# A change to a kernel

A Trainium2 kernel in raw Bass. Each change is traced through the code before it is run; then its result is given, and at the end why.

## The inputs

From the reference program:

~~~python
D_MODEL = 1024
BATCH = 1
SEQ = 256
DEPTH = 2
CHUNK = 64
N_MIXERS = 2
POOL_WINDOWS = (2, 4, 8, 16)
POOL_GROUPS = len(POOL_WINDOWS)
POOL_GW = D_MODEL // POOL_GROUPS
N_HEADS = 16
HEAD_DIM = D_MODEL // N_HEADS
LEFT_CHUNKS = 8
BAND_CHUNKS = LEFT_CHUNKS + 1
BAND = BAND_CHUNKS * CHUNK
REL_CLIP = 256
D_FF = 2816
CONV_W = 3
N_A = (DEPTH + 1) // 2
N_B = DEPTH // 2
EPS = 1e-6
DEPTH_2 = 1
RET_HEADS = 8
RET_DK = 64
RET_DV = 128
RET_CHUNK = 128
ROPE_BASE = 10000.0
SB_HEADS = 8
SB_DH = 64
SB_BLOCK = 128
PEER_HEADS = 8
N_KEYS = 128
N_EXPERTS = N_KEYS * N_KEYS
PEER_TOPK = 16
PEER_DKEY = 256
PEER_CHUNK = 128
RET_QK = RET_HEADS * RET_DK
RET_V = RET_HEADS * RET_DV
SB_W = SB_HEADS * SB_DH
IN_SIZES = (RET_QK, RET_QK, RET_V, RET_V, SB_W, SB_W, SB_W, D_MODEL, D_MODEL)
IN_WIDTH = sum(IN_SIZES)
_drawn_inputs = setup_inputs
def setup_inputs(seed=0):
    out = dict(first_inputs(seed))
    for name, value in second_inputs(seed + 1).items():
        if name != "x":
            out[name + "_2"] = value
    return out
def setup_inputs(seed=0):
    import zlib
    import numpy as np
    out = dict(_drawn_inputs(seed))
    spreads = {}
    factors = {'attn_q_norm': 8.0,
     'attn_k_norm': 8.0,
     'attn_rel_bias': 3.495,
     'ffn_conv_b': 3.16,
     'norm_attn_2': 3.824,
     'ret_q_norm_2': 7.126,
     'ret_k_norm_2': 7.228,
     'ret_group_norm_2': 20.917,
     'sb_q_norm_2': 32.76,
     'sb_k_norm_2': 30.467,
     'norm_ffn_2': 28.128}
    for name, (base, spread) in spreads.items():
        noise = np.random.default_rng([zlib.crc32(name.encode()), seed]).standard_normal(out[name].shape)
        drawn = base * np.exp(spread * noise) if base else spread * noise
        out[name] = __import__('jax').numpy.asarray(drawn.astype(out[name].dtype))
    for name, factor in factors.items():
        out[name] = (out[name] * factor).astype(out[name].dtype)
    return out
~~~

## The kernel

This version passes the check below. Parts that the changes do not touch are left out, as marked.

~~~python
import math
from contextlib import ExitStack
import numpy as np
import concourse.bass as bass
from concourse import mybir
F = mybir.dt.float32
R = mybir.dt.float32r
U32 = mybir.dt.uint32
B16 = mybir.dt.bfloat16
ALU = mybir.AluOpType
ACT = mybir.ActivationFunctionType
AX = mybir.AxisListType.X
T = 256
D = 1024
KD = D // 128
# ... lines 16 to 18 left out
NRAW = 4
NSPLIT = 3
BLK = 1024
# ... lines 22 to 39 left out
def _order():
# ... lines 41 to 57 left out
    for half in range(2):
        for name in ("rv", "rqk"):
            names.extend((name, 4 * half + k) for k in range(4))
# ... lines 61 to 64 left out
    for m in range(1, 7):
        names.append(("rbr", m))
        if m < 6:
            names.append(("wout", m - 1))
    names.extend([("rbr", 7), ("wout", 5), ("wout", 6), ("wout", 7)])
    names.extend(("pq", k) for k in range(16))
    names.extend(("u", k) for k in range(128))
    names.extend(("w", k) for k in range(128))
    return names
ORDER = _order()
N_BLOCKS = len(ORDER)
AT = {name: b for b, name in enumerate(ORDER)}
ENTRY = [0, AT["gate0", 0], AT["qk", 8], AT["gate1", 0], AT["sqk", 0], AT["pq", 0]]
GAIN = ["mix_norm0", "ffn_norm0", "mix_norm1", "ffn_norm1", "norm_attn_2", "norm_ffn_2"]
SECOND = [b + 1 for b in ENTRY[1:]]
OWN = {b + i: i for b in ENTRY[1:] for i in range(2)}
_ring = [b for b in range(N_BLOCKS) if b not in OWN]
RING = {b: q % NSPLIT for q, b in enumerate(_ring)}
AFTER = {b: _ring[q - NSPLIT] if q >= NSPLIT else None for q, b in enumerate(_ring)}
AFTER.update((ENTRY[r] + i, ENTRY[r - 1] + i if r > 1 else None) for r in range(1, 6) for i in range(2))
ATT, MIX, PQ, UP, WP = AT["qk", 8], AT["sqk", 0], AT["pq", 0], AT["u", 0], AT["w", 0]
NQUAD = T // 4
ROUTED = 39
QUAD = [ROUTED + 11 * i // 8 for i in range(NQUAD)]
QUAD_AT = {c: i for i, c in enumerate(QUAD)}
def low_on_pool(b):
    return PQ + 5 <= b < UP + ROUTED + 2 and b != UP + 1
DIRECT = {UP + 20, UP + 22, UP + 35, UP + 37}
LOW = []
_made = [0, 0]
for _b in range(N_BLOCKS):
    _made[low_on_pool(_b)] += _b not in DIRECT
    LOW.append((low_on_pool(_b), _made[low_on_pool(_b)]))
# ... lines 98 to 104 stand in the diff
    _made[high_on_pool(_b)] += _b not in DIRECT
    HIGH.append((high_on_pool(_b), _made[high_on_pool(_b)]))
NAT_BANK = [(4, 5), (6, 7), (4, 5), (6, 7), (4, 5), (6, 7), (4, 5), (4, 5)]
NAT_LAST = [3, 7, 11, 15, 3, 7, 19, 27]
NTR_BANK = [(0, 1), (2, 3), (0, 1), (6, 7), (0, 1), (2, 3), (4, 5), (2, 3)]
SCALED = {0: 0, 2: 1, 4: 2, 5: 3}
SPREAD = {1: 0, 3: 1, 4: 2, 5: 3}
SCO_BANK = (2, 3)
PTR_BANK = (0, 1)
PV_BANK = [4, 5, 2, 3]
Z_BANK = [(0, 1), (2, 3)] * 2
SCO_SLOT = {10: 0, 11: 1, 13: 2, 14: 3, 19: 4, 20: 5, 22: 6, 23: 7}
PV_SLOT = {20: 0, 21: 1, 24: 2, 26: 3}
VT_SLOT = {21: 0, 22: 1, 25: 2, 27: 3}
STICK_SLOT = {12: (0, 1), 20: (2, 3)}
RETENTION = 31
GATED_SLOT = {42: 0, 44: 1, 49: 2, 54: 3}
RBR_SLOT = {57: 0, 58: 1, 60: 2, 62: 3, 64: 4, 66: 5, 68: 6, 69: 7}
EXP_SLOT = {20: 0, 36: 1}
def tokens_before(c):
    return 4 * meets_before(c)
def tmg_of(c):
    return sum(tokens_before(k) > 0 for k in range(c))
def meets_before(c):
    return sum(at + 2 <= c for at in QUAD)
def mixer_bank(i):
    return (6, 4, 5)[i % 3]
def made_at(b, end):
    return {end - 3: (b + 2, b + 3), end - 2: (b + 3, b + 4)}.get(b, (b + 2,))
def c128(i):
    return slice(128 * i, 128 * i + 128)
def head_rows(a):
    return slice(64 * a, 64 * a + 64)
# ... lines 138 to 144 left out
def build(nc, wall, par, con, xt, rel, keys, out):
    ctx = ExitStack()
    with ctx:
        def sb(name, shape, dt=F, where=None):
            return (where or ctx).enter_context(nc.sbuf_tensor(name, shape, dt))
        def sem(name):
            return ctx.enter_context(nc.semaphore(name))
        XT = sb("XT", [128, KD, T])
        HH, HL = sb("HH", [128, KD, T], R), sb("HL", [128, KD, T], R)
        RAW = sb("RAW", [128, NRAW, BLK])
        WH, WL = sb("WH", [128, NSPLIT, BLK], R), sb("WL", [128, NSPLIT, BLK], R)
        PAR, COM = sb("PAR", [128, NPAR]), sb("COM", [128, NCOMMON])
        NHALF, ONEC, WARM = sb("NHALF", [128, 2, 8]), sb("ONEC", [128, 1]), sb("WARM", [128, 1])
        RN = sb("RN", [128, T])
        SM = [sb(f"SM{i}", [128, 2]) for i in range(3)]
        bank = [ctx.enter_context(nc.psum_tensor(f"ps{i}", [128, 512], F)) for i in range(8)]
# ... lines 161 to 219 left out
        MROT = GB[:, :, :].rearrange("p k t -> p (k t)").rearrange("p (g t c) -> p g t c", g=2, t=2)
        IOTA, STARTS, FIFTEEN = ROUTE[:, 0:128], ROUTE[:, 128:144], ROUTE[:, 144:145].bitcast(U32)
        BIG3 = BIG[:, :].rearrange("p (c t) -> p c t", t=T)
        XO = XT[:, :, :].rearrange("p k t -> p (k t)").rearrange("p (b c) -> p b c", b=4)
        XB = XT[:, :, :].rearrange("p k t -> p (k t)").bitcast(B16)
        ONEH = XB.rearrange("p (s a w i t) -> p s a w i t", s=2, a=4, w=2, t=2)
        OH2 = OH2[:, :, :].rearrange("p s (w i t) -> p s w i t", w=2, t=2)
        top = 128 * T
        def scratch(m, n):
            nonlocal top
            top -= m * n
            return BIG[:, top:top + m * n].rearrange("p (m n) -> p m n", n=n)
        KEY, QT = scratch(2, 128), scratch(16, T)
        SC = [scratch(16, 128), scratch(16, 128)]
        I1F, I2F, GT = (scratch(8, 16) for _ in range(3))
        S2 = scratch(1, 256)[:, 0, :]
        TV = [scratch(16, 16), scratch(16, 16)]
        TI = [scratch(16, 16).bitcast(U32), scratch(16, 16).bitcast(U32)]
        CV = scratch(8, 16)
        CI, AB = scratch(8, 16).bitcast(U32), scratch(8, 16).bitcast(U32)
        AF, BF, DIF, IF = scratch(8, 16), scratch(8, 16), scratch(8, 16), scratch(16, 16)
        CAND, OH = [scratch(8, NCAND) for _ in range(2)], scratch(1, 2048)[:, 0, :]
        SMX = scratch(1, 8)[:, 0, :]
        OH4 = OH.rearrange("p (h a b) -> p h a b", h=8, a=16)
        assert top // T > ROUTED
        d_x = [sem(f"d_x{i}") for i in range(4)]
        d_raw = [sem(f"d_raw{i}") for i in range(NRAW)]
        d_rel = [sem(f"d_rel{i}") for i in range(4)]
        d_dec = [sem(f"d_dec{i}") for i in range(4)]
        d_par, d_con, d_win, d_mid, d_iota, d_key, d_out = (sem(n) for n in (
            "d_par", "d_con", "d_win", "d_mid", "d_iota", "d_key", "d_out"))
        s_blk, s_hi, s_hip, s_lo, s_lop = (sem(n) for n in ("s_blk", "s_hi", "s_hip", "s_lo", "s_lop"))
# ... lines 252 to 257 stand in the diff
            "s_ev", "s_evn", "s_hsum", "s_hms", "s_hpow", "s_hinv", "s_htr", "s_hrt", "s_hsel", "s_hfin"))
        s_em, s_nsq, s_nq, s_nred, s_nms, s_npw, s_niv, s_nsc, s_nt, s_nev = (sem(n) for n in (
            "s_em", "s_nsq", "s_nq", "s_nred", "s_nms", "s_npw", "s_niv", "s_nsc", "s_nt", "s_nev"))
        s_mb, s_sco, s_bia, s_max, s_neg, s_exp, s_rec, s_ptr, s_pt, s_pv, s_an, s_at, s_ah, s_al = (sem(n) for n in (
            "s_mb", "s_sco", "s_bia", "s_max", "s_neg", "s_exp", "s_rec", "s_ptr", "s_pt", "s_pv", "s_an", "s_at", "s_ah",
            "s_al"))
        s_z, s_zc, s_zb, s_zx, s_zl, s_zn, s_zs, s_zt, s_za, s_ze, s_zv, s_sbh, s_sbl = (sem(n) for n in (
            "s_z", "s_zc", "s_zb", "s_zx", "s_zl", "s_zn", "s_zs", "s_zt", "s_za", "s_ze", "s_zv", "s_sbh", "s_sbl"))
        s_tab, s_rc, s_rs, s_rr, s_u1, s_ud, s_u2, s_uy, s_u3, s_uc, s_uq, s_ug, s_rth, s_rtl = (sem(n) for n in (
            "s_tab", "s_rc", "s_rs", "s_rr", "s_u1", "s_ud", "s_u2", "s_uy", "s_u3", "s_uc", "s_uq", "s_ug", "s_rth", "s_rtl"))
        s_rgs, s_gas, s_gbs, s_sbm, s_rp = (sem(n) for n in ("s_rgs", "s_gas", "s_gbs", "s_sbm", "s_rp"))
        s_xin, s_xn, s_qt, s_pqk, s_scm, s_sc, s_route, s_gt, s_rtr = (sem(n) for n in (
            "s_xin", "s_xn", "s_qt", "s_pqk", "s_scm", "s_sc", "s_route", "s_gt", "s_rtr"))
        s_cand = sem("s_cand")
        s_oh, s_pd, s_pp, s_bt, s_mm, s_mc, s_gel, s_tmg, s_xo = (sem(n) for n in (
            "s_oh", "s_pd", "s_pp", "s_bt", "s_mm", "s_mc", "s_gel", "s_tmg", "s_xo"))
        def halves(b):
            if b in OWN:
                return EH[:, OWN[b], :], EL[:, OWN[b], :]
            return WH[:, RING[b], :], WL[:, RING[b], :]
        def wait_place(eng, b):
            if AFTER[b] is not None:
                eng.wait_ge(s_blk, AFTER[b] + 1)
        def wait_low(eng, b):
            if b in DIRECT:
                eng.wait_ge(s_blk, b + 1)
                return
            pool_made, n = LOW[b]
            eng.wait_ge(s_lop if pool_made else s_lo, n)
        def low(eng, b):
            pool_made, n = HIGH[b]
            eng.wait_ge(s_hip if pool_made else s_hi, n)
            wh, wl = halves(b)
            ins = eng.tensor_tensor(wl, RAW[:, b % NRAW, :], wh.bitcast(F), ALU.subtract)
            ins.then_inc(s_lop if LOW[b][0] else s_lo, 1)
        def sync_program(sp):
            sp.dma_start(PAR[:, :], par).then_inc(d_par, 16)
# ... lines 295 to 306 stand in the diff
                if ATT + 7 <= b < ATT + 23 and (b - ATT - 7) % 4 == 0:
                    g = (b - ATT - 7) // 4
                    sp.dma_start(B[:, 4 * g:4 * g + 4, :], rel[:, 4 * g:4 * g + 4, :]).then_inc(d_rel[g], 16)
                if b == MIX + 5:
                    sp.wait_ge(s_x, 32)
                    for name, t in (("mask", MASK), ("tri", TRI), ("ones", ONES), ("cen", CEN)):
                        sp.dma_start(t[:, :], con_at(name)).then_inc(d_mid, 16)
                    for name, t in (("cos", CS), ("sin", SN)):
                        sp.dma_start(t[:, :, :], con_at(name).rearrange("p (t d) -> p t d", t=2)).then_inc(d_mid, 16)
                    sp.dma_start(SEL1[:, :], con_at("sel1", 8)[:, 0:256]).then_inc(d_mid, 16)
                if MIX + 14 <= b < MIX + 22 and (b - MIX) % 2 == 0:
                    m = (b - MIX - 14) // 2
                    o = CCOL["decay"][0] + 768 * m
                    sp.dma_start(DEC[:, 2 * m:2 * m + 2, :], con[:, o:o + 768].rearrange("p (h c) -> p h c", h=2)).then_inc(d_dec[m], 16)
                if b == PQ + 6:
                    sp.wait_ge(s_n1, 6)
                    sp.dma_start(ROUTE[:, :], con_at("route")).then_inc(d_iota, 16)
                    sp.dma_start(KEY, keys).then_inc(d_key, 16)
            for s in range(NRAW):
                sp.wait_ge(d_raw[s], 16 * len(range(s, N_BLOCKS, NRAW)))
            for k in range(4):
                sp.wait_ge(s_xo, k + 1)
                sp.dma_start(out[k // 2, :, 512 * (k % 2):512 * (k % 2) + 512], XO[:, k, :]).then_inc(d_out, 16)
            sp.wait_ge(d_out, 64)
        def pool_program(pool):
            def power(r):
                pool.wait_ge(s_ms, r + 1)
                pool.tensor_tensor(SM[0][:, :], SM[1][:, :], NHALF[:, 0, 0:2], ALU.pow).then_inc(s_pw, 1)
            def group_power(g):
                pool.wait_ge(s_nms, g + 1)
                pool.tensor_tensor(NR[0][:, g], NR[1][:, g], NHALF[:, :, :], ALU.pow).then_inc(s_npw, 1)
            def low_if_mine(b):
                if low_on_pool(b) and b not in DIRECT:
                    low(pool, b)
            def high(b):
                pool.wait_ge(d_raw[b % NRAW], 16 * (b // NRAW + 1))
                wait_place(pool, b)
                pool.tensor_copy(halves(b)[0], RAW[:, b % NRAW, :]).then_inc(s_hip, 1)
            def second(r):
                high(ENTRY[r] + 1)
            pool.memset(NHALF[:, :, :], -0.5).then_inc(s_const, 1)
            pool.memset(ONEC[:, :], 1.0).then_inc(s_const, 1)
# ... lines 349 to 357 stand in the diff
                    q = JF * l + j
                    pool.wait_ge(s_silu, q + 1)
                    pool.tensor_tensor(FS[:, j % 2, :], FS[:, j % 2, :], RN[:, :], ALU.mult).then_inc(s_srn, 1)
            ffn(0)
            second(2)
            for n in range(3, 31):
                if n in (5, 9, 13, 17):
                    group_power(n // 4 - 1)
                if n == 10:
                    power(2)
                for b in made_at(ATT + n, ENTRY[3]):
                    if high_on_pool(b):
                        high(b)
            power(3)
            ffn(1)
            second(4)
            for n in range(3, 71):
                if n in (5, 8, 28):
                    group_power({5: 4, 8: 5, 28: 7}[n])
                if n == 9:
                    power(4)
                for b in made_at(MIX + n, ENTRY[5]):
                    if high_on_pool(b):
                        high(b)
                for m in range(4):
                    if n - RETENTION - 5 * m == 5:
                        pool.wait_ge(s_hms, m + 1)
                        pool.tensor_tensor(MS[m % 2][0][:, :, :], MS[m % 2][1][:, :, :], NHALF[:, :, 0:2],
                                           ALU.pow).then_inc(s_hpow, 1)
            power(5)
            def candidates(t_):
                tv = TV[t_].rearrange("p (h s) k -> p h s k", s=2)
                pool.wait_ge(s_route, KEYS_DONE[t_])
# ... lines 391 to 397 left out
            for b in range(PQ + 3, WP):
                if b - UP in CAND_SLOT:
                    candidates(CAND_SLOT[b - UP])
                low_if_mine(b + 2)
                if high_on_pool(b + 2):
                    high(b + 2)
        def scalar_program(act):
            def high(b):
                act.wait_ge(d_raw[b % NRAW], 16 * (b // NRAW + 1))
                wait_place(act, b)
                act.activation(halves(b)[0], RAW[:, b % NRAW, :], ACT.Copy).then_inc(s_hi, 1)
            def enter(r):
                b0 = ENTRY[r]
                def square(m):
                    act.activation(SQN[:, m, :], XT[:, m, :], ACT.Square).then_inc(s_sq, 1)
                if r:
                    act.wait_ge(s_n1, r)
                for m in range(KD):
                    if r in (2, 4) and m == 4:
                        high(b0 + 2)
                    if r == 0:
                        act.wait_ge(d_x[m // 2], 16)
                    else:
                        act.wait_ge(s_x, 8 * r - 8 + m + 1)
                    act.activation(HH[:, m, :], XT[:, m, :], ACT.Identity, scale=par_col(GAIN[r], m)).then_inc(s_hh, 1)
                    if r not in (2, 4) and m in (1, 3, 5):
                        square(m // 2)
                if r in (2, 4):
                    high(b0 + 3)
                    for m in range(KD):
                        square(m)
                        if m == 3:
                            high(b0 + 4)
                    return
                for m in range(3, KD):
                    square(m)
                if r:
                    high(b0 + 3)
# ... lines 436 to 448 stand in the diff
                    high(2)
            high(4)
            act.wait_ge(s_iv, 4)
            for k in range(4):
                act.wait_ge(s_blk, k // 2 + 1)
                act.activation(ZN[:, k % 2, 512 * (k // 2):512 * (k // 2) + 512], bank[k][:, :], ACT.Copy,
                               scale=SM[0][:, k % 2:k % 2 + 1]).then_inc(s_pn, 1)
            enter(1)
            def ffn(l):
                def conv_now(j):
                    act.wait_ge(s_v0, JF * l + j + 1)
                    act.activation(FC[:, j % 2, :], FG[:, j % 2, :], ACT.Identity, bias=par_col(f"conv_b{l}", j),
                                   scale=par_col(f"conv{l}", 44 + j)).then_inc(s_a1, 1)
                def silu(j):
                    act.wait_ge(s_cv, JF * l + j + 1)
                    act.activation(FS[:, j % 2, :], FC[:, j % 2, :], ACT.Silu).then_inc(s_silu, 1)
                def product_high(j):
                    if j >= 3:
                        act.wait_ge(s_blk, AT[f"out{l}", j - 3] + 1)
                    act.wait_ge(s_v3, JF * l + j + 1)
                    act.activation(FH[:, j % 3, :], FP[:, j % 2, :], ACT.Copy).then_inc(s_gh, 1)
                conv_now(0)
                silu(0)
                high(ENTRY[1 + 2 * l] + 5)
                conv_now(1)
                product_high(0)
                for j in range(1, JF - 1):
                    if j > 1:
                        high(AT[f"val{l}", j] + 2)
                    high(AT[f"gate{l}", j + 1] + 2)
                    silu(j)
                    high(AT[f"gate{l}", j + 1] + 3)
# ... lines 481 to 483 left out
                high(AT[f"out{l}", JF - 1])
                product_high(JF - 1)
                high(AT[f"out{l}", JF - 1] + 1)
            def natural(dst, c, two, b):
                act.wait_ge(s_blk, b + 1)
                for t_ in range(2):
                    act.activation(dst[:, t_, 512 * c:512 * c + 512], bank[two[t_]][:, :], ACT.Identity,
# ... lines 491 to 493 left out
            def group_squares(g, squares):
                act.wait_ge(s_blk, (ATT if g < 4 else MIX) + NAT_LAST[g] + 1)
# ... lines 496 to 527 left out
            for n in range(3, 31):
# ... lines 529 to 531 left out
                if n == 20:
                    natural(VN, 0, (4, 5), ATT + 19)
                if n == 24:
                    natural(VN, 1, (6, 7), ATT + 23)
# ... lines 536 to 539 left out
                for b in made_at(ATT + n, ENTRY[3]):
                    if not high_on_pool(b):
                        high(b)
                if n in (8, 16):
                    act.wait_ge(s_blk, ATT + NAT_LAST[n // 4 - 1] + 1)
# ... lines 545 to 563 left out
            def stick_softplus(two):
# ... lines 565 to 567 left out
                for m in two:
                    act.wait_ge(s_zx, m + 1)
                    act.activation(LS[:, m % 2, :], LS[:, m % 2, :], ACT.Ln, bias=ONEC[:, :]).then_inc(s_zl, 1)
# ... lines 571 to 592 left out
            for n in range(3, 71):
# ... lines 594 to 598 left out
                if n == 12:
                    act.wait_ge(s_iv, 20)
                    natural(SV, 0, (4, 5), MIX + 11)
                if n in (16, 24):
                    natural(RV, n // 24, (6, 7), MIX + n - 1)
# ... lines 604 to 607 left out
                for b in made_at(MIX + n, ENTRY[5]):
                    if not high_on_pool(b):
                        high(b)
# ... lines 611 to 647 left out
            def scores_copied(q4):
                act.wait_ge(s_iv, 24)
                for t_ in range(2):
                    act.wait_ge(s_scm, 2 * q4 + t_ + 1)
                    act.activation(SC[t_][:, 4 * q4:4 * q4 + 4, :],
                                   bank[7 - t_][:, :].rearrange("p (a b) -> p a b", b=128), ACT.Identity,
# ... lines 654 to 657 left out
            def gelu(c):
                n = tokens_before(c)
                act.wait_ge(s_blk, UP + c + 1)
# ... lines 661 to 684 left out
            for l in range(3, 16):
                query(l - 1)
                high(PQ + l + 2)
                if l in (5, 9, 13):
                    scores_copied(l // 4 - 1)
            for m in range(KD):
# ... lines 691 to 695 left out
                act.activation(HH[:, m, :], XT[:, m, :], ACT.Copy).then_inc(s_hh, 1)
            query(15)
            high(UP + 2)
            for c in range(128):
                if c:
# ... lines 701 to 703 left out
                    if not high_on_pool(UP + c + 2) and UP + c + 2 not in DIRECT:
                        high(UP + c + 2)
# ... lines 706 to 712 left out
            def activations_high(c):
                if c >= 2:
                    act.wait_ge(s_blk, WP + c - 1)
# ... lines 716 to 718 left out
            for c in range(127):
                activations_high(c + 1)
                if WP + c + 2 < N_BLOCKS:
                    high(WP + c + 2)
        def tensor_program(pe):
            def mm(o, l, r, start, stop):
                return pe.matmul(o, l, r, start=start, stop=stop, skip_group_check=True)
            def mm3(o, lh, ll, rh, rl, start, stop):
                mm(o, lh, rh, start, False)
                mm(o, lh, rl, False, False)
                return mm(o, ll, rh, False, stop)
            def project(b, o, hi, lo, nk=KD, base=0, per_k=None, done_k=None):
                wh, wl = halves(b)
                for k in range(nk):
                    if per_k is not None:
                        pe.wait_ge(s_hl, per_k + k + 1)
# ... lines 735 to 742 left out
            def direct(b, o):
                pe.wait_ge(d_raw[b % NRAW], 16 * (b // NRAW + 1))
                for k in range(KD):
                    ins = mm(o, RAW[:, b % NRAW, c128(k)], XT[:, k, :], k == 0, k == KD - 1)
                ins.then_inc(s_blk, 1)
            def accumulate(b, hi, lo, first=False, free=None, at=0):
                wait_low(pe, b)
                wh, wl = halves(b)
                for m in range(KD):
                    if free is not None and m % 2 == 0:
                        free(m // 2)
                    ins = mm3(acc(m, at), wh[:, c128(m)], wl[:, c128(m)], hi, lo, first and m % 2 == 0, False)
                ins.then_inc(s_blk, 1)
            def accumulate_last(b, ops, made, first=0):
                wait_low(pe, b)
                pe.wait_ge(*made[0])
                for i, m0, n in ((0, 0, 4), (1, 0, 2), (0, 4, 2), (1, 2, 2), (0, 6, 2), (1, 4, 2), (1, 6, 2)):
                    wh, wl = halves(b + i)
                    if i and m0 == 0:
                        wait_low(pe, b + 1)
                        pe.wait_ge(*made[1])
                    for m in range(m0, m0 + n):
                        ins = mm3(acc(m, first), wh[:, c128(m)], wl[:, c128(m)], *ops[i], False, i == 1)
                    if m == 7:
                        ins.then_inc(s_blk, 1)
                    elif i:
                        ins.then_inc(s_acc, 1)
            def natural(b, kb, two, per_k=None):
                wait_low(pe, b)
                wh, wl = halves(b)
                for k2 in range(2):
                    if per_k is not None:
                        pe.wait_ge(s_hl, per_k + 2 * kb + k2 + 1)
                    for t_ in range(2):
                        k, c = 2 * kb + k2, slice(512 * k2, 512 * k2 + 512)
                        ins = mm3(bank[two[t_]][:, :], HH[:, k, c128(t_)], HL[:, k, c128(t_)], wh[:, c], wl[:, c],
                                  k == 0, k == KD - 1)
                ins.then_inc(s_blk, 1)
            def norm_sum(r, o):
                pe.wait_ge(s_sum, 4 * r + 4)
                mm(o[:, 0:1], SQN[:, 0, c128(0)], ONE, True, True)
                mm(o[:, 1:2], SQN[:, 0, c128(1)], ONE, True, True).then_inc(s_n1, 1)
            def norm_spread(r, o):
                pe.wait_ge(s_iv, 4 * r + 4)
                mm(o[:, c128(0)], SM[0][:, 0:1].to_broadcast([128, 128]), IDENT, True, True)
                mm(o[:, c128(1)], SM[0][:, 1:2].to_broadcast([128, 128]), IDENT, True, True).then_inc(s_bc, 1)
            def enter(r):
                b0 = ENTRY[r]
                b1, b2 = (bank[7], bank[7]) if r == 5 else (bank[0], bank[1])
                block(b0, bank[4][:, 0:T], per_k=8 * r)
                block(b0 + 1, bank[5][:, 0:T])
# ... lines 794 to 804 stand in the diff
                        for k in range(2):
                            c = slice(512 * g2 + 256 * k, 512 * g2 + 256 * k + 256)
                            ins = mm3(bank[t_ + 2 * half][:, o:o + 256], HH[:, 2 * g + k, c128(t_)],
# ... lines 808 to 813 stand in the diff
                    pe.wait_ge(s_pn, 2 if m == 0 else 4)
                o, g = bank[(4 + m) % 8], m // 2
                mm(o[:, 0:T], ZN[:, 0, c128(m)], WIN[:, g, 0:T], True, False)
                mm(o[:, 128:T], ZN[:, 1, c128(m)], WIN[:, g, T:384], False, True).then_inc(s_pm, 1)
            enter(1)
            def ffn(l):
                base = JF * l
                def out_block(j):
                    pe.wait_ge(s_gl, base + j + 1)
                    accumulate(AT[f"out{l}", j], FH[:, j % 3, :], FL[:, j % 3, :], j == 0)
                for j in range(1, JF):
                    if j >= 2:
                        pe.wait_ge(s_v3, base + j - 1)
                    block(AT[f"val{l}", j], bank[5 + 2 * (j % 2)][:, 0:T])
                    if j < JF - 1:
                        pe.wait_ge(s_v0, base + j)
                        block(AT[f"gate{l}", j + 1], bank[4 + 2 * ((j + 1) % 2)][:, 0:T])
                    if j < JF - 2:
                        out_block(j - 1)
                out_block(JF - 3)
                accumulate_last(AT[f"out{l}", JF - 2], [(FH[:, j % 3, :], FL[:, j % 3, :]) for j in (JF - 2, JF - 1)],
                                [(s_gl, base + j + 1) for j in (JF - 2, JF - 1)])
            ffn(0)
            def group_turned(g, nat):
                if g >= 6:
                    pe.wait_ge(s_rr, 4 * (g - 6) + 4)
                    pe.wait_ge(s_nsq, 2 * g + 2)
                elif g in SCALED:
                    pe.wait_ge(s_nsc, 2 * SCALED[g] + 2)
                else:
                    pe.wait_ge(s_nq, g + 1)
                    pe.wait_ge(s_nsq, 2 * g + 2)
                if g == 0:
# ... lines 847 to 853 left out
                for i in range(2):
                    for j in range(4):
                        ins = pe.transpose(bank[NTR_BANK[g][i]][:, c128(j)], nat[:, g % 2, j % 2, c128(2 * i + j // 2)], IDENT)
                    ins.then_inc(s_nt, 1)
            def scores(m):
# ... lines 859 to 861 left out
                for a in range(2):
                    o, r = bank[SCO_BANK[a]], head_rows(a)
                    mm(o[:, 0:128], Q[r, m, 0:128], K[r, m, 0:128], True, True)
                    mm(o[:, 128:384], Q[r, m, 128:256], K[r, m, :], True, True).then_inc(s_sco, 1)
            def turn(m):
# ... lines 867 to 871 left out
                for a in range(2):
                    for i in range(3):
                        ins = pe.transpose(bank[PTR_BANK[a]][:, c128(i)], SS[:, 2 * m + a, c128(i)], IDENT)
                    ins.then_inc(s_ptr, 1)
            def values(m):
# ... lines 877 to 881 left out
                for a in range(2):
                    h, c = 2 * m + a, T * (m % 2) + 64 * a
                    v0, v1 = (VN[:, t_, 64 * h:64 * h + 64] for t_ in range(2))
                    mm(o[:, c:c + 64], PT[:, h, 0:128], v0, True, True)
                    mm(o[:, c + 128:c + 192], PT[:, h, 128:T], v0, True, False)
                    ins = mm(o[:, c + 128:c + 192], PT[:, h, T:384], v1, False, True)
                ins.then_inc(s_pv, 1)
            def values_turned(g):
                pe.wait_ge(s_an, g + 1)
                for i in range(4):
                    ins = pe.transpose(bank[PV_BANK[g]][:, c128(i)], NSQ[:, 0, g % 2, c128(i)], IDENT)
# ... lines 893 to 898 left out
            for n in range(31):
                b = ATT + n
# ... lines 901 to 920 left out
                if n == 4:
                    norm_sum(2, bank[0])
# ... lines 923 to 936 left out
            def stick_scores(m):
# ... lines 938 to 943 left out
                for a in range(2):
                    o, r = bank[Z_BANK[m][a]], head_rows(a)
                    mm(o[:, 0:T], SK[r, m, 0:128], SQ[r, m, :], True, False)
                    mm(o[:, 0:128], IDENT, MASK[:, :], False, True)
                    mm(o[:, T:384], SK[r, m, 128:T], SQ[r, m, 128:T], True, False)
                    mm(o[:, T:384], IDENT, MASK[:, :], False, True).then_inc(s_z, 1)
            def stick_later(m):
                pe.wait_ge(s_zn, m + 1)
                for a in range(2):
                    o, n2 = bank[Z_BANK[m][a]], NS[:, m % 2, 384 * a:384 * a + 384]
                    mm(o[:, 0:T], TRI[:, :], n2[:, 0:T], True, False)
                    mm(o[:, 128:T], ONES[:, :], n2[:, T:384], False, False)
                    mm(o[:, T:384], TRI[:, :], n2[:, T:384], False, True).then_inc(s_zt, 1)
            def stick_values(m):
# ... lines 958 to 960 left out
                for a in range(2):
                    h, r, l2 = 2 * m + a, head_rows(a), LS[:, m % 2, 384 * a:384 * a + 384]
                    mm(o[r, 0:T], SV[:, 0, 64 * h:64 * h + 64], l2[:, 0:T], True, False)
                    ins = mm(o[r, 128:T], SV[:, 1, 64 * h:64 * h + 64], l2[:, T:384], False, True)
                ins.then_inc(s_zv, 1)
            def retention_scores(m):
# ... lines 967 to 971 left out
                for a in range(2):
                    o, r = bank[a], head_rows(a)
                    mm(o[:, 0:T], RK[r, m, 0:128], RQ[r, m, :], True, True)
                    mm(o[:, T:384], RK[r, m, 128:T], RQ[r, m, 128:T], True, True).then_inc(s_u1, 1)
            def retention_values(m):
# ... lines 977 to 982 left out
                for a in range(2):
                    h, o, st = 2 * m + a, T * a, ZS[:, m % 2, 384 * a:384 * a + 384]
                    mm(bank[2][:, o:o + T], RV[:, 0, c128(h)], st[:, 0:T], True, False)
                    ins = mm(bank[2][:, o + 128:o + T], RV[:, 1, c128(h)], st[:, T:384], False, True)
                ins.then_inc(s_u2, 1)
            def retention_centre(m):
# ... lines 989 to 991 left out
                mm(bank[3][:, :], CEN[:, :], LS[:, m % 2, 0:512], True, True).then_inc(s_u3, 1)
            def retention_sums(m):
# ... lines 994 to 997 left out
                for a in range(2):
                    for k in range(2):
                        ins = mm(bank[7][:, 2 * k + a:2 * k + a + 1], NS[:, m % 2, T * a + 128 * k:T * a + 128 * k + 128],
# ... lines 1001 to 1007 left out
            def retention_spread(m):
                pe.wait_ge(s_hrt, m + 1)
                pe.wait_ge(s_uy, min(m + 2, 4))
                for a in range(2):
                    ins = mm(bank[2][:, T * a:T * a + T], SEL1[0:2, c128(a)], MT[m % 2][0:2, :], True, True)
                ins.then_inc(s_hsel, 1)
            for n in range(71):
                b = MIX + n
# ... lines 1016 to 1060 left out
                if n == 4:
                    norm_sum(4, bank[0])
# ... lines 1063 to 1088 left out
            for k in range(4):
                for m in range(4):
                    ins = mm(bank[k][:, c128(m)], XT[:, 4 * (k % 2) + m, c128(k // 2)], IDENT, m == 0, False)
            ins.then_inc(s_xin, 1)
            def key_scores(q4):
                pe.wait_ge(d_key, 16)
                pe.wait_ge(s_qt, 4 * q4 + 4)
                for t_ in range(2):
# ... lines 1097 to 1100 left out
                    for l in range(4 * q4, 4 * q4 + 4):
                        ins = mm(bank[7 - t_][:, c128(l % 4)], QT[:, l, c128(t_)], KEY[:, l % 2, :], True, True)
                    ins.then_inc(s_scm, 1)
            def route_turn(t_):
                pe.wait_ge(s_gt, 3 * t_ + 3)
                pe.wait_ge(s_sc, 8)
                for i, src in enumerate((I1F, I2F, GT)):
                    ins = pe.transpose(bank[7][:, c128(i)], src.rearrange("p a b -> p (a b)"), IDENT)
                ins.then_inc(s_rtr, 1)
            def gate_matmuls(i):
# ... lines 1111 to 1115 left out
                for t in range(4):
                    for p in range(3):
                        ins = mm(o[:, c128(t)], ONEH[:, i % 2, 0, t // 2, :, t % 2], ONEH[:, i % 2, p + 1, t // 2, :, t % 2],
# ... lines 1119 to 1125 left out
            for c in range(128):
# ... lines 1127 to 1130 left out
                if UP + c in DIRECT:
                    direct(UP + c, bank[4 + (c + 1) % 2][:, 0:T])
                else:
                    block(UP + c, bank[4 + (c + 1) % 2][:, 0:T], per_k=48 if c == 0 else None)
# ... lines 1135 to 1140 left out
            for c in range(128):
                pe.wait_ge(s_gl, 2 * JF + 8 + c + 1)
                b, s = WP + c, c % 2
                wait_low(pe, b)
                wh, wl = halves(b)
                for k in range(4):
                    t, d = c128(k // 2), slice(512 * (k % 2), 512 * (k % 2) + 512)
# ... lines 1148 to 1151 left out
        def vector_program(dve):
# ... lines 1153 to 1156 left out
            def low_if_mine(b):
                if not low_on_pool(b):
                    low(dve, b)
            def squares_added(r, b=None):
                for k in range(1, 4):
                    if b and k == 2:
                        low(dve, b)
# ... lines 1164 to 1168 left out
                tt(SQN[:, 0, :], SQN[:, 0, :], SQN[:, 1, :], ALU.add).then_inc(s_sum, 1)
            def norm_mean(r, o):
                dve.wait_ge(s_n1, r + 1)
                dve.tensor_scalar(SM[1][:, :], o[:, 0:2], 1.0 / D, EPS, ALU.mult, ALU.add).then_inc(s_ms, 1)
            def norm_root(r):
                y, ms, rt = SM[2][:, :], SM[1][:, :], SM[0][:, :]
                dve.wait_ge(s_pw, r + 1)
                tt(y, rt, rt, ALU.mult).then_inc(s_iv, 1)
                dve.wait_ge(s_iv, 4 * r + 1)
                tt(y, y, ms, ALU.mult).then_inc(s_iv, 1)
                dve.wait_ge(s_iv, 4 * r + 2)
                dve.tensor_scalar(y, y, -0.5, 1.5, ALU.mult, ALU.add).then_inc(s_iv, 1)
                dve.wait_ge(s_iv, 4 * r + 3)
                tt(rt, rt, y, ALU.mult).then_inc(s_iv, 1)
            def enter(r):
                b0 = ENTRY[r]
                def x_low(m):
                    dve.wait_ge(s_hh, 8 * r + m + 1)
                    stt(HL[:, m, :], XT[:, m, :], par_col(GAIN[r], m), HH[:, m, :].bitcast(F), ALU.mult,
                        ALU.subtract).then_inc(s_hl, 1)
                for m in range(KD):
                    if r >= 2:
                        if m == 6:
                            dve.wait_ge(s_blk, b0)
                        elif m % 2 == 0:
                            dve.wait_ge(s_acc, 3 * (r - 2) + m // 2 + 1)
                        tt(XT[:, m, :], XT[:, m, :], acc(m, 4 if r == 3 else 0), ALU.add).then_inc(s_x, 1)
                    elif r == 1:
                        dve.wait_ge(s_xb, m + 1)
                        dve.wait_ge(s_pm, m + 1)
                        stt(XT[:, m, :], bank[(4 + m) % 8][:, 0:T], par_col("pool_scale", m), XT[:, m, :], ALU.mult,
                            ALU.add).then_inc(s_x, 1)
                    if m:
# ... lines 1202 to 1217 stand in the diff
                    return
                norm_mean(r, bank[7] if r == 5 else bank[0])
                low(dve, b0 + 3)
                norm_root(r)
                low(dve, b0 + 4)
                norm_taken(r, bank[7] if r == 5 else bank[1])
            def norm_taken(r, o):
                dve.wait_ge(s_bc, SPREAD[r] + 1)
                dve.tensor_copy(RN[:, :], o[:, 0:T]).then_inc(s_rn, 1)
                dve.wait_ge(s_rn, SPREAD[r] + 1)
            enter(0)
            enter(1)
            def ffn(l):
                base = JF * l
                def gate(j):
                    dve.wait_ge(s_blk, AT[f"gate{l}", j] + 1)
                    tt(FG[:, j % 2, :], bank[4 + 2 * (j % 2)][:, 0:T], RN[:, :], ALU.mult).then_inc(s_v0, 1)
                def conv(j):
                    s = j % 2
                    dve.wait_ge(s_a1, base + j + 1)
                    stt(FC[:, s, 1:T], FG[:, s, 0:T - 1], par_col(f"conv{l}", 22 + j), FC[:, s, 1:T], ALU.mult,
                        ALU.add).then_inc(s_v1, 1)
                    dve.wait_ge(s_v1, base + j + 1)
                    stt(FC[:, s, 2:T], FG[:, s, 0:T - 2], par_col(f"conv{l}", j), FC[:, s, 2:T], ALU.mult,
                        ALU.add).then_inc(s_cv, 1)
                def product(j):
                    dve.wait_ge(s_srn, base + j + 1)
                    dve.wait_ge(s_blk, AT[f"val{l}", j] + 1)
                    tt(FP[:, j % 2, :], FS[:, j % 2, :], bank[5 + 2 * (j % 2)][:, 0:T], ALU.mult).then_inc(s_v3, 1)
                def product_low(j):
                    s = j % 2
                    dve.wait_ge(s_gh, base + j + 1)
                    tt(FL[:, j % 3, :], FP[:, s, :], FH[:, j % 3, :].bitcast(F), ALU.subtract).then_inc(s_gl, 1)
                gate(0)
                conv(0)
                low(dve, ENTRY[1 + 2 * l] + 5)
# ... lines 1254 to 1256 left out
                for j in range(1, JF - 1):
                    if j > 1:
                        low(dve, AT[f"val{l}", j] + 2)
                    conv(j)
                    low(dve, AT[f"gate{l}", j + 1] + 2)
                    product(j)
                    gate(j + 1)
                    if j < JF - 2:
                        low(dve, AT[f"gate{l}", j + 1] + 3)
                    product_low(j)
                conv(JF - 1)
                low(dve, AT[f"out{l}", JF - 2])
                product(JF - 1)
                product_low(JF - 1)
                low(dve, AT[f"out{l}", JF - 1])
                low(dve, AT[f"out{l}", JF - 1] + 1)
# ... lines 1273 to 1336 left out
            for n in range(3, 31):
# ... lines 1338 to 1359 left out
                for b in made_at(ATT + n, ENTRY[3]):
# ... lines 1361 to 1394 left out
            def rotated(g, t_):
                i, src = g - 6, heads(bank[NAT_BANK[g][t_]][:, :])
                c, s, o = heads(MROT[:, 0, t_, :]), heads(MROT[:, 1, t_, :]), heads(NAT[:, g % 2, t_, :])
                if t_ == 0:
                    dve.wait_ge(s_tab, 4)
                    dve.wait_ge(s_blk, MIX + NAT_LAST[g] + 1)
# ... lines 1401 to 1446 left out
            for n in range(3, 71):
# ... lines 1448 to 1466 left out
                for c in (n - 1,):
                    b = MIX + c
# ... lines 1469 to 1487 left out
                for b in made_at(MIX + n, ENTRY[5]):
# ... lines 1489 to 1582 left out
            def rows(t_):
                cols = c128(t_)
# ... lines 1585 to 1624 left out
            for m in range(KD):
                stt(XT[:, m, :], XT[:, m, :], par_col("norm_ffn_2", m), RN[:, :], ALU.mult, ALU.mult).then_inc(s_xn, 1)
# ... lines 1627 to 1633 left out
            for m in range(KD):
                dve.wait_ge(s_hh, 48 + m + 1)
                tt(HL[:, m, :], XT[:, m, :], HH[:, m, :].bitcast(F), ALU.subtract).then_inc(s_hl, 1)
# ... lines 1637 to 1649 left out
            for c in range(ROUTED, 128):
# ... lines 1651 to 1653 left out
                low_if_mine(UP + c + 2)
# ... lines 1655 to 1661 left out
            for c in range(127):
                activations_low(c + 1)
                if WP + c + 2 < N_BLOCKS:
                    low_if_mine(WP + c + 2)
            for k in range(4):
                if k == 3:
                    dve.wait_ge(s_blk, N_BLOCKS)
# ... lines 1669 to 1685 left out
def _wall(i):
# ... lines 1687 to 1710 left out
    w = np.empty((N_BLOCKS, 128, BLK), np.float32)
# ... lines 1712 to 1731 left out
def _constants():
# ... lines 1733 to 1745 left out
    starts = [sum(LEVELS[u][1] * LEVELS[u][2] for u in range(v)) + k * w for v, (_, n, w) in enumerate(LEVELS) for k in range(n)]
# ... lines 1747 to 1768 left out
def kernel(**inputs):
# ... lines 1770 to 1772 left out
    arrays = {
        "wall": (N_BLOCKS, 128, BLK),
# ... lines 1775 to 1781 left out
    args = [nc.dram_tensor(n, a if n == "wall" else a.shape, F, kind="ExternalInput").ap() for n, a in arrays.items()]
    out = nc.dram_tensor("out", (2, 128, D), F, kind="ExternalOutput").ap()
    build(nc, *args, out)
    arrays["wall"] = _wall(i)
# ... lines 1786 to 1788 left out
~~~

## The check

Each version is built for the chip and then run in the instruction-level simulator with its race detector on. The run must end, and the outputs must be finite and agree with the reference within bounds. A version can fail by a data race, a semaphore race, a deadlock, NaN or inf, wrong values, a read of memory that it has not written, or a refusal by the build. The simulator fills memory that was never written with NaN and refuses most reads of bytes that still belong to an earlier tile.

## Change 1, to the kernel above

~~~diff
--- before.py
+++ after.py
@@ -98,7 +98,7 @@
 HIGH_ATT = (13, 14, 16, 17, 22, 23, 25, 26)
 HIGH_MIX = (15, 16, 17, 23, 24, 25, 38, 46, 51, 55)
 def high_on_pool(b):
-    return b in (SECOND[0], SECOND[1], SECOND[3]) or b - ATT in HIGH_ATT or b - MIX in HIGH_MIX or UP + ROUTED + 4 <= b < WP
+    return b < 2 or b in (SECOND[0], SECOND[1], SECOND[3]) or b - ATT in HIGH_ATT or b - MIX in HIGH_MIX or UP + ROUTED + 4 <= b < WP
 HIGH = []
 _made = [0, 0]
 for _b in range(N_BLOCKS):
@@ -252,6 +252,7 @@
         s_x, s_hh, s_hl, s_sq, s_sum, s_n1, s_ms, s_pw, s_iv, s_bc, s_rn, s_acc = (sem(n) for n in (
             "s_x", "s_hh", "s_hl", "s_sq", "s_sum", "s_n1", "s_ms", "s_pw", "s_iv", "s_bc", "s_rn", "s_acc"))
         s_const, s_bs, s_xb, s_pn, s_pm = (sem(n) for n in ("s_const", "s_bs", "s_xb", "s_pn", "s_pm"))
+        s_warm = sem("s_warm")
         s_v0, s_a1, s_v1, s_cv, s_silu, s_srn, s_v3, s_gh, s_gl = (sem(n) for n in (
             "s_v0", "s_a1", "s_v1", "s_cv", "s_silu", "s_srn", "s_v3", "s_gh", "s_gl"))
         s_ev, s_evn, s_hsum, s_hms, s_hpow, s_hinv, s_htr, s_hrt, s_hsel, s_hfin = (sem(n) for n in (
@@ -295,12 +296,14 @@
             for k in range(4):
                 two = slice(2 * k, 2 * k + 2)
                 sp.dma_start(XT[:, two, :], xt[:, two, :]).then_inc(d_x[k], 16)
+                if k == 0:
+                    sp.dma_start(RAW[:, 0, :], wall[0]).then_inc(d_raw[0], 16)
             sp.dma_start(COM[:, :], con[:, 0:NCOMMON]).then_inc(d_con, 16)
-            for b in range(N_BLOCKS):
+            for b in range(1, N_BLOCKS):
                 if b >= NRAW:
                     wait_low(sp, b - NRAW)
                 sp.dma_start(RAW[:, b % NRAW, :], wall[b]).then_inc(d_raw[b % NRAW], 16)
-                if b == 1:
+                if b == 3:
                     sp.dma_start(WIN[:, :, :], con_at("win").rearrange("p (g c) -> p g c", g=4)).then_inc(d_win, 16)
                 if b == ATT + 5:
                     sp.wait_ge(s_x, 16)
@@ -349,9 +352,11 @@
             pool.wait_ge(d_par, 16)
             at_b, at_s = PCOL["pool_b"], PCOL["pool_scale"]
             pool.tensor_tensor(BS[:, :], PAR[:, at_b:at_b + 8], PAR[:, at_s:at_s + 8], ALU.mult).then_inc(s_bs, 1)
+            high(0)
+            high(1)
+            second(1)
             pool.wait_ge(s_const, 1)
             power(0)
-            second(1)
             power(1)
             def ffn(l):
                 for j in range(JF):
@@ -436,13 +441,14 @@
                     high(b0 + 4)
                 if r in (1, 3):
                     act.activation(WARM[:, :], ONEC[:, :], ACT.Silu)
+            act.wait_ge(s_const, 2)
+            act.activation(WARM[:, :], ONEC[:, :], ACT.Identity)
             act.wait_ge(d_par, 16)
             enter(0)
-            high(0)
-            high(1)
             act.wait_ge(s_bs, 1)
             act.wait_ge(s_const, 2)
             act.wait_ge(s_hl, 8)
+            act.wait_ge(s_warm, 1)
             for m in range(KD):
                 act.activation(XT[:, m, :], XT[:, m, :], ACT.Identity, bias=BS[:, m:m + 1]).then_inc(s_xb, 1)
                 if m == 3:
@@ -794,11 +800,13 @@
                 norm_sum(r, b1)
                 block(b0 + 2, bank[6][:, 0:T])
                 norm_spread(r, b2)
-            pe.wait_ge(d_con, 16)
-            norm_sum(0, bank[7])
+            pe.wait_ge(d_x[0], 16)
+            for _ in range(4):
+                ins = mm(bank[6][:, 0:T], XT[:, 0, c128(0)], XT[:, 0, :], True, True)
+            ins.then_inc(s_warm, 1)
             for half in range(2):
                 wait_low(pe, half)
-                pe.wait_ge(s_hl, 8)
+                pe.wait_ge(s_hl, 4 * half + 4)
                 for t_ in range(2):
                     for g2 in range(2):
                         g, o = 2 * half + g2, 256 * g2
@@ -808,6 +816,9 @@
                                       HL[:, 2 * g + k, c128(t_)], WH[:, half, c], WL[:, half, c],
                                       g2 == 0 and k == 0, k == 1)
                 ins.then_inc(s_blk, 1)
+                if half == 0:
+                    pe.wait_ge(d_con, 16)
+                    norm_sum(0, bank[7])
             pe.wait_ge(d_win, 16)
             for m in range(KD):
                 if m in (0, 4):
@@ -1202,16 +1213,18 @@
                         x_low(m - 1)
                     if r in (2, 4) and m in (3, 5):
                         low(dve, b0 + (m - 1) // 2)
+                    if r == 0 and m == 4:
+                        low(dve, 0)
                 x_low(KD - 1)
                 if r in (2, 4):
                     low(dve, b0 + 3)
                     squares_added(r, b0 + 4)
                     return
+                if r == 0:
+                    low(dve, 1)
                 squares_added(r)
                 if r == 0:
-                    low(dve, 0)
                     norm_mean(0, bank[7])
-                    low(dve, 1)
                     norm_root(0)
                     for b in (2, 3, 4):
                         low(dve, b)
~~~

### Trace

1. Hunks in order.
- `high_on_pool`: adds `b < 2`, which shifts every HIGH count on `s_hip` and `s_hi`.
- New semaphore `s_warm`.
- sync: block 0's load into `RAW[:, 0, :]` moves behind the first XT piece. The loop starts at 1 and the WIN load moves from b == 1 to b == 3.
- pool: `high(0)`, `high(1)` and `second(1)` now precede `power(0)`.
- scalar: a WARM Identity after `s_const` 2; `high(0)` and `high(1)` removed; a wait on `s_warm` before the in-place bias.
- tensor: four matmuls into bank 6 from XT; `s_hl` wait 8 becomes `4 * half + 4`; `d_con` and `norm_sum(0, bank[7])` move behind half 0.
- vector: `low(0)` moves to m == 4 and `low(1)` before `squares_added`.

2. Do the HIGH counts match the order of the increments? The table walks blocks upward: block 0 gives (pool, 1), block 1 gives (pool, 2). `act` makes `high(2)` and `high(4)`, and DVE makes `low` of 2, 3, 4. With `SECOND[0] = ENTRY[1] + 1`, that fits ENTRY[1] = 2 and SECOND[0] = 3, although part of `_order` is left out. So HIGH[2] = (ACT, 1), HIGH[3] = (pool, 3), HIGH[4] = (ACT, 2). Pool issues `high(0)`, `high(1)`, `second(1)` = `high(3)`, giving `s_hip` 1, 2, 3. ACT's first two highs are now 2 and 4, giving `s_hi` 1, 2. Every later pool entry, such as SECOND[1], is two higher in both table and actual count; every later ACT entry is two lower in both. The counts agree.

3. Does any other loop make block 0 or 1 a second time or skip it? The `made_at` loops start at ATT + 3 and MIX + 3, and the last pool loop at PQ + 3, so `b < 2` is never met there. Blocks 0 and 1 are each made once, on Pool.

4. Loads. `d_raw[0]` gets 16 from the moved load, then block 4 adds 16 after `wait_low(sp, 0)`. The loop from 1 leaves the total `16 * len(range(0, N_BLOCKS, NRAW))` unchanged. No printed branch of the loop tests b == 0. WIN is issued after block 3, and b = 1, 2, 3 carry no wait because `b >= NRAW` is false. The WIN load therefore cannot be stuck behind a wait; PE still has `pe.wait_ge(d_win, 16)`. Block 4 overwrites RAW slot 0 only after `low(0)` completes, and `low(0)` itself waits for Pool's `s_hip` 1, so both readers are done.

5. Could the new Pool order stall? `high(0)` waits `d_raw[0]` 16, `high(1)` waits `d_raw[1]` 16, and `second(1)` waits `d_raw[3]` 16. AFTER is None for 0, 1 and 3 (r = 1 gives None). All three loads are issued without dependence on compute. `power(0)` then waits `s_ms` 1 as before. The operands are RAW float32 into a float32r half in SBUF, the same form that Pool's `high` already had for `second`; no PSUM is touched, which the Trainium skill's PSUM page forbids to GpSimd. `second(1)` now writes `EH[:, 1, :]` before `power(0)`; the allocation lines of EH are left out, so an alias there cannot be examined. ACT's `high(2)` writes the sibling half `EH[:, 0, :]` with no wait on the norm either.

6. DVE and PE in the first entry: is there a cycle? DVE trip m = 1 does `x_low(0)`, and m = 4 does `x_low(3)` and then `low(0)`. `s_hl` is 4 there and `s_lo` becomes 1. Then `x_low(4)` to `x_low(7)` bring `s_hl` to 8, `low(1)` brings `s_lo` to 2, and `squares_added(0)` follows. LOW[0] = (DVE, 1), LOW[1] = (DVE, 2), and blocks 2, 3, 4 follow, so the order is kept. PE half 0 needs `s_lo` 1 and `s_hl` 4; it does not depend on the norm. PE then waits `d_con` and `s_sum` 4, which DVE reaches without anything from PE. Half 1 needs `s_lo` 2 and `s_hl` 8, already earlier on DVE. DVE's `norm_mean` waits `s_n1` 1, now after half 0 on PE, which is reachable. There is no cycle.

7. Is `4 * half + 4` enough? Half 0 uses g = 0, 1, hence `HH` and `HL` rows 2g + k = 0 to 3, made by `x_low(0..3)`: `s_hl` 4. Each `x_low` waits `s_hh`, so HH is covered. Half 1 uses rows 4 to 7: `s_hl` 8. The rows match. WH of blocks 0 and 1 is written by Pool now; PE's `wait_low` needs `low`, which waited for `s_hip`, so the order carries through.

8. The warm matmuls. They read `XT[:, 0, 0:128]` and `XT[:, 0, :]`, float32, 128 stationary columns and 256 moving. `direct` uses the same operand type. `d_x[0]` 16 covers XT rows 0 and 1, so nothing unwritten is read. The output is 256 fp32 = 1 KiB of bank 6, within one bank. Who overwrites XT row 0? ACT's in-place bias, now behind `act.wait_ge(s_warm, 1)`. The increment sits on the fourth matmul, and the Trainium skill's TensorE page says matmuls complete in program order, so the other three are done. ACT's and DVE's concurrent accesses in the entry are reads only.

9. Bank 6 and bank 7 afterwards. Bank 6's next printed writer is PE at m = 2, `bank[(4 + 2) % 8]`, with start True; PE after PE in issue order, and no engine reads the warm result. Bank 7 receives `norm_sum(0)` between halves; halves write banks 0, 1 then 2, 3. DVE reads bank 7 after `s_n1`. PE writes bank 7 again at m = 3, after `s_pn` 2, which ACT gives after `s_iv` 4, which follows `norm_mean`. Separated.

10. Does SQN or COM lose a guard? ACT rewrites SQN in `enter(1)` only after `act.wait_ge(s_n1, 1)`, still on the moved `norm_sum`. COM's ONE is read after `d_con`, which sits just before `norm_sum`; IDENT in `norm_spread` comes later on PE. Half 0 itself reads only HH, HL, WH, WL. HH is rewritten in `enter(1)` after `s_x`, which follows `s_pm`, past both halves.

11. ACT removals and additions. `high(0)` and `high(1)` took their `d_raw` and place waits with them; the Pool copies repeat them. The WARM Identity reads ONEC after `s_const` 2, when both Pool memsets have completed. WARM is later written only by ACT with Silu, and no printed line reads it. `s_warm` reaches 1 with a single increment, so no other increment can meet its wait. Printed semaphores number about 140, below the 256 on the core, of which some are reserved.

12. Ring reuse: block 5 takes WH slot 0 after `s_blk` 1, and half 0 is still the first increment of `s_blk`. The block behind block 1 waits `s_blk` 2, half 1's increment. Unchanged order.

13. No fault is found. The riskiest new access is the warm matmul's read of XT row 0 against ACT's in-place bias, closed by `act.wait_ge(s_warm, 1)`. The remaining doubt is the unseen placement of EH. The forecast is that the version passes.

Verdict before the run: it passes the check (chance of passing: 90 in 100).

### Result

The version passed the check. It also gave the right result on a Trainium2 chip.

## Why change 1 passed

A near version failed with a data race:

~~~text
RaceCondition: Single-core race (core 0)
WRITE(XT) without proper synchronization with prior op READ(XT) which is PE instruction #4, but this WRITE is only synchronized with PE instructions through #0.
Prior Instruction I-4907 :  PE Matmult out=[dt.float32@ps6_set:[[512, 128], [1, 256]]] in=[dt.float32@XT_set:[[2048, 128], [1, 256]], dt.float32@XT_set:[[2048, 128], [1, 128]]] start_tensor_calc=True stop_tensor_calc=True tile_size=(128, 128) tile_position=(0, 0) 
[cut]
~~~

From that version to this one:

~~~diff
--- before.py
+++ after.py
@@ -253,4 +253,5 @@
             "s_x", "s_hh", "s_hl", "s_sq", "s_sum", "s_n1", "s_ms", "s_pw", "s_iv", "s_bc", "s_rn", "s_acc"))
         s_const, s_bs, s_xb, s_pn, s_pm = (sem(n) for n in ("s_const", "s_bs", "s_xb", "s_pn", "s_pm"))
+        s_warm = sem("s_warm")
         s_v0, s_a1, s_v1, s_cv, s_silu, s_srn, s_v3, s_gh, s_gl = (sem(n) for n in (
             "s_v0", "s_a1", "s_v1", "s_cv", "s_silu", "s_srn", "s_v3", "s_gh", "s_gl"))
@@ -448,4 +449,5 @@
             act.wait_ge(s_const, 2)
             act.wait_ge(s_hl, 8)
+            act.wait_ge(s_warm, 1)
             for m in range(KD):
                 act.activation(XT[:, m, :], XT[:, m, :], ACT.Identity, bias=BS[:, m:m + 1]).then_inc(s_xb, 1)
@@ -801,5 +803,6 @@
             pe.wait_ge(d_x[0], 16)
             for _ in range(4):
-                mm(bank[6][:, 0:T], XT[:, 0, c128(0)], XT[:, 0, :], True, True)
+                ins = mm(bank[6][:, 0:T], XT[:, 0, c128(0)], XT[:, 0, :], True, True)
+            ins.then_inc(s_warm, 1)
             for half in range(2):
                 wait_low(pe, half)
~~~

The new risk is a reader of XT where none stood on the tensor queue before. The four warm matmuls read `XT[:, 0, c128(0)]` and `XT[:, 0, :]`. ACT later rewrites the same row in place with `act.activation(XT[:, m, :], XT[:, m, :], ACT.Identity, bias=BS[:, m:m + 1])`.

ACT's other waits there, `s_bs`, `s_const` and `s_hl`, are incremented by Pool and DVE, and none follows a warm matmul. Only `act.wait_ge(s_warm, 1)` orders the write behind PE. `ins.then_inc(s_warm, 1)` sits on the fourth matmul, and the Trainium skill's TensorE page states that matmuls complete in program order, so one increment covers all four.

The near version lacks exactly the semaphore, the wait and the increment. Its message names a WRITE(XT) against READ(XT) by "PE instruction #4", a Matmult into ps6 with a 256-column moving operand: likely the fourth warm matmul. The write was "only synchronized with PE instructions through #0". The message as printed does not name the writer; likely it is ACT's bias update.

That a write needs an order behind an earlier read on another engine comes from the message and from the skill's account of unsynchronised engines. With the three additions the simulator passed, and the chip run, separately, gave the right result.

The trace in hindsight. Step 8 decided it: it asked who overwrites XT row 0, named `act.wait_ge(s_warm, 1)` and placed the increment on the last matmul. The near version's race confirms that this line carries the order.



Recounted: the printed semaphores come to exactly 140 with `s_warm`, as step 11 estimated.

Steps 2 and 5 rested partly on left-out lines: `_order` for ENTRY[1] = 2, and the allocation of EH. Step 10 takes ONE to lie in COM without a printed definition. The check's pass reports no fault from these in this version, and the chip's right result is a separate observation; neither shows the hidden layout.

To carry over. When matmuls are added only to warm the array, check which engine next overwrites the operands they read, and that its write is ordered behind the last of them, as here by a wait on a semaphore which that matmul increments.
